# A change to a kernel

A Trainium2 kernel in Tile. Each change is traced through the code before it is run; then its result is given, and at the end why.

## The inputs

From the reference program:

~~~python
D_MODEL = 1024
BATCH = 1
SEQ = 512
DEPTH = 1
GRID_W = 64
CTX_LEN = 256
H_RET = 4
RET_DK = 128
RET_DV = 128
RET_W = H_RET * RET_DV
H_GDN = 4
GDN_DK = 128
GDN_DV = 128
GDN_W = H_GDN * GDN_DV
SHORT_CONV = 3
CHUNK = 128
ROPE_BASE = 10000.0
N_STATE = 2 * RET_W + 2 * GDN_W + 4 * H_GDN
N_QUERY = 2 * RET_W + 2 * GDN_W + 2 * D_MODEL
N_IN = N_STATE + N_QUERY
N_EXPERTS = 64
TOP_K = 8
N_GROUPS = 8
TOPK_GROUPS = 4
D_EXPERT = 256
D_SHARED = 256
ROUTED_SCALE = 2.5
EXPERT_BLOCK = 128
EPS = 1e-6
D_MIX = D_MODEL
CONV_CH = D_MIX // 2
CONV_WIDTH = 31
N_HEADS = 8
HEAD_DIM = (D_MIX - CONV_CH) // N_HEADS
ATTN_W = N_HEADS * HEAD_DIM
NA_ROWS = 8
NA_COLS = 16
QB_W = 16
KB_W = 32
N_EXPERTS_2 = 16
D_EXPERT_2 = 2048
EC_FACTOR = 2
N_MOD = 6
NEG_INF = -1e30
W_IN_COLS = 2 * CONV_CH + 3 * ATTN_W
_drawn_inputs = setup_inputs
def setup_inputs(seed=0):
    out = dict(first_inputs(seed))
    for name, value in second_inputs(seed + 1).items():
        if name != "x":
            out[name + "_2"] = value
    return out
def setup_inputs(seed=0):
    import zlib
    import numpy as np
    out = dict(_drawn_inputs(seed))
    spreads = {}
    factors = {'norm_mix_post': 3.65,
     'norm_ffn_post': 5.486,
     'ret_gn_w': 4.362,
     'gdn_norm_w': 4.1,
     'ctx_2': 3.268,
     'b_mod_2': 4.5,
     'norm_mix_g_2': 8.0,
     'conv_b_2': 8.0,
     'conv_ln_g_2': 8.0,
     'conv_ln_b_2': 8.0,
     'rpb_2': 8.0,
     'norm_ffn_g_2': 8.0}
    for name, (base, spread) in spreads.items():
        noise = np.random.default_rng([zlib.crc32(name.encode()), seed]).standard_normal(out[name].shape)
        drawn = base * np.exp(spread * noise) if base else spread * noise
        out[name] = jnp.asarray(drawn.astype(out[name].dtype))
    for name, factor in factors.items():
        out[name] = (out[name] * factor).astype(out[name].dtype)
    return out
~~~

## The kernel

This version passes the check below. Parts that the changes do not touch are left out, as marked.

~~~python
import math
from contextlib import ExitStack
from types import SimpleNamespace
import numpy as np
import concourse.bass as bass
import concourse.tile as tile
from concourse import mybir
from concourse._compat import with_exitstack
F32 = mybir.dt.float32
F32R = mybir.dt.float32r
BF = mybir.dt.bfloat16
I32 = mybir.dt.int32
U32 = mybir.dt.uint32
AF = mybir.ActivationFunctionType
OP = mybir.AluOpType
# ... lines 16 to 18 left out
P = 128
D = 1024
ND = 8
NX = 512
NC_ = 256
NT = 768
# ... lines 25 to 39 stand in the diff
    sq = np.zeros((N_SQ, 128, 128), np.float32)
    sq[C_ID] = p == f
    sq[C_UI] = p <= f
# ... lines 43 to 51 stand in the diff
    inv = (10000.0 ** (-np.arange(32, dtype=np.float32) / np.float32(32))).astype(np.float32)
    ang = np.concatenate([(tok // 64).astype(np.float32)[:, None] * inv,
                          (tok % 64).astype(np.float32)[:, None] * inv], axis=-1)
    cos = np.cos(ang).astype(np.float32).reshape(4, 128, 64).transpose(1, 0, 2).reshape(128, 256)
    sin = np.sin(ang).astype(np.float32)
    sin = np.concatenate([-sin, sin], axis=-1).reshape(4, 128, 128).transpose(1, 0, 2).reshape(128, 512)
    i = np.arange(128, dtype=np.float32)
    pos = np.zeros((128, 8), np.float32)
    pos[:, 0] = 127 - i
    pos[:, 1] = i
    pos[:, 2] = i + 1
    pos[:, 3] = 128 - i
    pos[:, 4] = 128.0
    pos[:, 5] = i
    nm = np.zeros((128, 4, 32), np.float32)
    for n in range(4):
        b0 = min(max(16 * n - 8, 0), 32)
        for q in range(128):
            gp, r, c8 = q // 64, (q // 8) % 8, q % 8
            qc = 16 * n + 8 * gp + c8
            c0 = min(max(qc - 8, 0), 48)
            for w in range(32):
                kc = b0 + w
# ... lines 75 to 89 stand in the diff
        self.nc = tc.nc
        self.cp = ctx.enter_context(tc.tile_pool(name="cp", bufs=1))
        self.wp = ctx.enter_context(tc.tile_pool(name="wp", bufs=NW))
        self.up = ctx.enter_context(tc.tile_pool(name="up", bufs=1))
        self.pp = ctx.enter_context(tc.tile_pool(name="pp", bufs=8, space=PSUM))
        self.dp = ctx.enter_context(tc.tile_pool(name="dp", bufs=1, space=DRAM))
        self.uid = 0
        self.chains = []
    def nm(self, s):
        self.uid += 1
        return f"{s}_{self.uid}"
    @staticmethod
    def shaped(v, shape):
        if len(shape) == 2:
            return v.rearrange("p (a b) -> p a b", a=shape[0])
        if len(shape) == 3:
            return v.rearrange("p (a b c) -> p a b c", a=shape[0], b=shape[1])
        if len(shape) == 4:
            return v.rearrange("p (a b c d) -> p a b c d", a=shape[0], b=shape[1], c=shape[2])
        return v
    def ps(self, *shape):
        t = self.pp.tile([P, 512], F32, tag="b", name=self.nm("ps"))
        if not shape:
            return t
        return self.shaped(t[:, :int(np.prod(shape))], shape)
    def u(self, *shape, dt=F32, parts=P, name="u"):
        n = int(np.prod(shape))
        words = (n + 1) // 2 if dt == BF else n
        for tag, size, bufs in CLASSES:
            if words <= size:
                break
        else:
            raise ValueError(shape)
        t = self.up.tile([P, size * (2 if dt == BF else 1)], dt, tag=tag, bufs=bufs, name=self.nm(name))
        return self.shaped(t[:parts, :n], shape)
    def wload(self, src):
        t = self.wp.tile([P, 2048], F32, tag="w", name=self.nm("w"))
        n = int(np.prod(src.shape[1:]))
        v = self.shaped(t[:, :n], tuple(src.shape[1:]))
        self.nc.sync.dma_start(v, src)
        return v
    def wrows(self, name, r0, n):
        return self.wload(self.a[name][r0:r0 + n * P].rearrange("(k p) f -> p k f", p=P))
    def wcols(self, name, c0, n):
        return self.wload(self.a[name][:, c0:c0 + n].rearrange("(k p) f -> p k f", p=P))
# ... lines 135 to 138 left out
    def rsqrt(self, x, n, name="rs"):
# ... lines 140 to 147 left out
        nc.vector.tensor_mul(t, t, x)
        c = self.u(n, name="rqc")
        nc.vector.tensor_scalar(c, t, 0.375, -1.25, op0=OP.mult, op1=OP.add)
# ... lines 151 to 156 stand in the diff
            self.nc.tensor.matmul(ps, l, r, start=(i == 0), stop=(i == n - 1))
    def transposes(self, ps, srcs, parts=P):
        for i, s in enumerate(srcs):
            self.nc.tensor.transpose(ps[:, i], s, self.ident[:parts, :parts])
    def start(self, *gens):
        self.chains += gens
# ... lines 163 to 169 left out
    def dense(self, ps, pairs, every=2):
        n = len(pairs)
        for i, (l, r) in enumerate(pairs):
            self.nc.tensor.matmul(ps, l, r, start=(i == 0), stop=(i == n - 1))
            if i % every == every - 1:
                self.tick()
    def setup(self):
        nc, cp, a = self.nc, self.cp, self.a
        rows = self.u(P, name="rows")
        nc.scalar.dma_start(rows, a["rows"])
        self.cst = cp.tile([P, O_END], F32, name="cst")
# ... lines 181 to 188 stand in the diff
        self.col = cp.tile([P, P], F32, name="col")
        nc.vector.tensor_copy(self.col, pt[:, 0])
        bc = cp.tile([P, 24], F32, name="bc24")
        nc.scalar.dma_start(bc, a["heads"].rearrange("(o f) -> o f", o=1).to_broadcast([P, 24]))
# ... lines 193 to 199 stand in the diff
        nc.scalar.activation(e, src, AF.Exp, scale=-1.0)
        nc.vector.tensor_scalar(e, e, 1.0, None, op0=OP.add)
        nc.vector.reciprocal(e, e)
        nc.vector.tensor_mul(cm[:, :, 0:2], src.rearrange("p (r k) -> p k r", r=2),
                             e.rearrange("p (r k) -> p k r", r=2))
        return cm
    def mod_part(self, w, b, cm, mcol, bk, pause):
# ... lines 207 to 209 left out
        for g in range(4):
            for r in range(2):
# ... lines 212 to 219 stand in the diff
            for _ in range(pause):
                yield
        nc.vector.tensor_add(brow, brow, ps)
        yield
        pt = self.ps(4, P)
        self.transposes(pt, [brow[:, j * P:(j + 1) * P] for j in range(4)])
        yield
        dst = mcol.rearrange("p (b g j) r -> p b g j r", b=3, g=4)[:, bk]
        for r in range(2):
            nc.vector.tensor_copy(dst[:, :, :, r], pt.rearrange("p j (g q) -> p g j q", g=4)[:, :, :, r])
    def bcast_row(self, cols, name):
        nc = self.nc
        dst = self.u(D, name=name)
        for h in range(2):
# ... lines 234 to 238 left out
            nc.scalar.copy(dst[:, h * 512:(h + 1) * 512], ps.rearrange("p a b -> p (a b)"))
# ... lines 240 to 244 left out
    def rms_stats(self, tiles):
        nc, n = self.nc, len(tiles)
        ss = self.u(n, name="ss")
        for t, x in enumerate(tiles):
# ... lines 249 to 252 left out
    def mod_cols(self, gcol, mcol, which_sc, r, tag):
        A = self.cp.tile([P, ND], F32, name="A" + tag)
        self.nc.vector.scalar_tensor_tensor(A, mcol[:, which_sc * 8:which_sc * 8 + 8, r], 1.0, gcol,
                                            op0=OP.add, op1=OP.mult)
        return A
    def normed_T(self, tiles, A, B, name, perm=False):
        return self.feat_T(self.normed(tiles), A, B, name, perm)
    def normed(self, tiles):
        nc = self.nc
        rs = self.rms_stats(tiles)
        xs = []
        for t, x in enumerate(tiles):
            y = self.u(D, name="xs")
# ... lines 266 to 274 stand in the diff
        views, big = [], None
        for k in range(ND):
            if k % per == 0:
                big = self.u(per, n * P, name=name)
            pt = self.ps(n, P)
            self.transposes(pt, [x[:, k * P:(k + 1) * P] for x in xs])
            dst, src = big[:, k % per], pt.rearrange("p t f -> p (t f)")
            if perm:
                src = src.rearrange("p (r m c) -> p r m c", m=8, c=8)
                dst = dst.rearrange("p (m r c) -> p r m c", m=8, c=8)
            nc.vector.tensor_scalar(dst, src, A[:, k:k + 1], B[:, k:k + 1], op0=OP.mult, op1=OP.add)
            views.append(big[:, k % per])
        return views
# ... lines 288 to 293 stand in the diff
            nc.scalar.dma_start(ct[t], a["ctx"][t * P:(t + 1) * P])
        for t in range(4):
            nc.scalar.dma_start(xt[t], a["x"][t * P:(t + 1) * P])
        cm = self.silu_cols(R_C, "1")
# ... lines 298 to 310 stand in the diff
        self.gsp = self.dp.tile([16, P, NX], F32, name="gsp")
        self.start(self.later_mods(cm))
        self.gates_ab()
        gs = [SimpleNamespace(p=p, k=0, v=0, q=0, z=[]) for p in range(2)]
        for g in gs:
            self.gdn_feats(g)
# ... lines 317 to 328 stand in the diff
        yield from self.ret_consts()
        for bk in (1, 2):
            yield from self.mod_part("w_mod", "b_mod", cm, self.mcol, bk, 2)
        cm2 = self.silu_cols(R_C2, "2")
# ... lines 333 to 353 stand in the diff
        nc, cp = self.nc, self.cp
        yield
        pt = self.ps(6, 16)
        self.transposes(pt, [sb[:, t * P:(t + 1) * P] for t in range(6)], 16)
        yield
        new = lambda n: cp.tile([P, 6, 8], F32, name=n)
        z, t1 = self.u(6, 8), self.u(6, 8)
        be, la, g, gl, eg, egl, et, neg = [new(n) for n in ("be", "la", "g", "gl", "eg", "egl", "et", "neg")]
        bc = [P, 6, 8]
        nc.vector.tensor_add(z, pt[:, :, 0:8], self.dtb[:, None, :].to_broadcast(bc))
        nc.scalar.activation(be, pt[:, :, 8:16], AF.Exp, scale=-1.0)
        nc.vector.tensor_scalar(be, be, 1.0, None, op0=OP.add)
# ... lines 366 to 369 left out
        nc.scalar.activation(t1, t1, AF.Exp)
# ... lines 371 to 374 left out
        nc.scalar.activation(ea, self.alog, AF.Exp)
# ... lines 376 to 379 left out
        for i, c in enumerate((C_UI, C_LI, C_ONE)):
            nc.tensor.matmul(pv[:, i], self.sq(c), la, start=True, stop=True)
# ... lines 382 to 386 left out
        nc.scalar.activation(eg, g, AF.Exp)
        nc.scalar.activation(egl, gl, AF.Exp)
        nc.scalar.activation(et, t1, AF.Exp)
# ... lines 390 to 394 left out
    def gdn_feats(self, g):
        p = g.p
        g.Kx, g.Kc, g.kTx, g.kTc = [self.u(2, n, P, name="gK") for n in (4, 2)] + \
# ... lines 398 to 416 stand in the diff
        ts = []
        for ps, n in parts:
            t = self.u(n, name="cvt")
            nc.scalar.activation(t, ps, AF.Copy, scale=taps[1])
            nc.vector.scalar_tensor_tensor(t[:, 1:n], ps[:, 0:n - 1], taps[0], t[:, 1:n], op0=OP.mult, op1=OP.add)
            nc.vector.scalar_tensor_tensor(t[:, 0:n - 1], ps[:, 1:n], taps[2], t[:, 0:n - 1], op0=OP.mult, op1=OP.add)
            ts.append(t)
        yield
        ths = []
        for t, (_, n) in zip(ts, parts):
            th = self.u(n, name="cvh")
            nc.scalar.activation(th, t, AF.Tanh, scale=0.5)
            ths.append(th)
        yield
        for t, th in zip(ts, ths):
            nc.vector.scalar_tensor_tensor(t, th, 1.0, t, op0=OP.add, op1=OP.mult)
        yield
        return ts
    def to_rows(self, ts, dsts, scale=1.0):
        pts = []
        for t, d in zip(ts, dsts):
            n = d.shape[1]
            pt = self.ps(n, P)
            self.transposes(pt, [t[:, i * P:(i + 1) * P] for i in range(n)])
            pts.append(pt)
        yield
        for pt, d in zip(pts, dsts):
# ... lines 444 to 470 left out
        for pt, d in zip(pts, dsts):
            self.nc.scalar.copy(d, pt.rearrange("p a b -> p (a b)"))
        yield
    def gdn_k(self, g, j, px, pc):
        ts = yield from self.conv_silu([(px, NX), (pc, NC_)], 4 + 2 * g.p + j)
# ... lines 476 to 483 left out
    def gdn_v(self, g, j, px, pc):
        ts = yield from self.conv_silu([(px, NX), (pc, NC_)], 8 + 2 * g.p + j)
        yield from self.to_rows(ts, [g.Vx[:, j], g.Vc[:, j]], 0.5)
        g.v += 1
    def gdn_q(self, g, j, px):
        nc = self.nc
        ts = yield from self.conv_silu([(px, NX)], 2 * g.p + j)
        qn, qT = self.u(4, P, name="qn"), self.u(NX, name="qT")
        yield from self.to_rows(ts, [qn])
        yield from self.unit_rows([qn], RSQ_DK)
        yield from self.to_cols([qn], [qT])
        if j == 0:
            g.qs = [self.u(2, 4, P, name="qs") for _ in range(2)]
        while g.k < 2:
            yield
        pq = self.ps(4, P)
        for n in range(4):
            nc.tensor.matmul(pq[:, n], g.kT(j, n), qT[:, n * P:(n + 1) * P], start=True, stop=True)
        yield
        for d in range(2):
            q = g.QE[d][:, 4 * j:4 * j + 4]
            nc.vector.tensor_mul(q, q, pq)
        yield
        for d in range(2):
            c = 4 * d + 2 * g.p + j
            qw = self.u(4, P, name="qw")
            nc.vector.tensor_mul(qw, qn, self.eg[:, 0:4, c:c + 1].to_broadcast([P, 4, P]))
            yield
            yield from self.to_cols([qw], [g.qs[d][:, j].rearrange("p a b -> p (a b)")])
        g.q += 1
# ... lines 514 to 582 left out
    def gdn_scan(self, g):
# ... lines 584 to 595 left out
        for step in range(6):
# ... lines 597 to 629 left out
            if step < 5:
                p3 = self.ps(4, P)
                for i, (d, h) in enumerate(ch):
                    nc.tensor.matmul(p3[:, i], g.Kt(h, n_(d)), vt[d, h], start=True, stop=True)
            if step > 1:
                p4 = self.ps(4, P)
                for i, (d, h) in enumerate(ch):
# ... lines 637 to 640 left out
            if step < 5:
                for i, (d, h) in enumerate(ch):
# ... lines 643 to 648 left out
            if step > 1:
                for d in range(2):
                    n = n_(d)
                    dst = o.rearrange("p (h n) f -> p h n f", h=2)[:, :, n]
                    if n in started:
                        nc.vector.tensor_add(dst, dst, p4[:, 2 * d:2 * d + 2])
                    else:
# ... lines 656 to 667 stand in the diff
    def gated(self, g, on, br, c0):
        nc = self.nc
        while len(g.z) < 2:
            yield
        self.yT[br][g.p] = self.u(2, NX, name="yT")
        for j in range(2):
            pt = self.ps(4, P)
            self.transposes(pt, [on[:, j * 4 + n] for n in range(4)])
            yield
            nc.vector.scalar_tensor_tensor(self.yT[br][g.p][:, j], pt.rearrange("p a b -> p (a b)"),
# ... lines 678 to 690 stand in the diff
        Ad = self.u(32, 32, name="Ad")
        nc.gpsimd.memset(Ad[:, 24:], 0.0)
        for i in range(4):
            for d in range(2):
                nc.gpsimd.tensor_copy(Ad[q(i), 8 * d:8 * d + 8], Lx[d][q(i), :, q(i)])
                nc.scalar.copy(Ad[q(i), 16 + 4 * d:20 + 4 * d], Lc[d][q(i), :, q(i)])
# ... lines 697 to 700 left out
        for _ in range(3):
# ... lines 702 to 717 left out
        def part(Ls, nI, d, b0, out):
# ... lines 719 to 723 left out
            src = Uc if d == 0 else Tc
# ... lines 725 to 733 left out
            for i in range(nI):
                for m in range(2):
                    lo, hi = q(2 * m), q(2 * m + 1)
# ... lines 737 to 744 left out
            for i in range(nI):
                s = b0 + i
                for m in range(2):
                    lo, hi = q(2 * m), q(2 * m + 1)
# ... lines 749 to 771 left out
            nc.scalar.copy(Pd[64:128], p3[64:128])
# ... lines 773 to 789 left out
        live = []
        while parts or live:
            if parts:
                live.append(parts.pop(0))
            live = [x for x in live if next(x, self) is not self]
# ... lines 795 to 816 stand in the diff
        b, c = self.u(2, 2, 64, name="rpb"), self.u(2, 2, 64, name="rpc")
        nc.vector.tensor_mul(c, pv, self.cos[:, t, None, None, :].to_broadcast([P, 2, 2, 64]))
        for r in range(2):
            nc.vector.tensor_mul(b[:, :, r], pv[:, :, 1 - r], self.sin[:, t, r:r + 1, :].to_broadcast([P, 2, 64]))
        nc.gpsimd.tensor_add(dst, c.rearrange("p h r f -> p h (r f)"), b.rearrange("p h r f -> p h (r f)"))
    def ret_feats(self, r):
        nc, p = self.nc, r.p
        r.Kx, r.Kc = self.u(2, 4, P, name="rKx"), self.u(2, 2, P, name="rKc")
        r.Vx, r.Vc = self.u(2, 4, P, name="rVx"), self.u(2, 2, P, name="rVc")
# ... lines 826 to 837 stand in the diff
                else:
                    self.rope(ps, t, (r.Kx if what == "k" else r.Qx)[:, :, t])
    def ret_chain(self, r):
# ... lines 841 to 846 left out
        for h in range(2):
# ... lines 848 to 853 left out
            for i in range(0, 5, 2):
                ns = [[order[d][j] for j in range(i, min(i + 2, 5))] for d in range(2)]
                vws = []
                for d in range(2):
                    for n in ns[d]:
                        vw = self.u(P, name="vw")
                        nc.vector.tensor_scalar(vw, r.Vt(h, n), self.rw[:, 0, 4 * d + hh:][:, :1], None, op0=OP.mult)
                        vws.append(vw)
# ... lines 862 to 920 left out
        for dt_ in range(8):
# ... lines 922 to 934 left out
    def phase_b(self):
        nc, a, cp, mcol, mT = self.nc, self.a, self.cp, self.mcol, self.mT
# ... lines 937 to 945 left out
        A = self.mod_cols(self.col[:, R_GFFN:R_GFFN + 8], mcol, 4, 0, "f1")
# ... lines 947 to 949 left out
        for t in range(4):
            pm = []
# ... lines 952 to 965 left out
        for e in range(NE + 2):
            if e == 0:
                self.ex_T(st[0])
            if e + 2 <= NE:
                i = (e + 2) % 4
                if e + 2 == NE:
                    idx, sw = self.over_slots(self.xk[:, 0])
# ... lines 973 to 977 left out
            if e < NE:
                wg, wu = [self.wload(a[n][e].rearrange("(k p) f -> p k f", p=P)) for n in ("w_gate", "w_up")]
# ... lines 980 to 991 left out
            if e > 0:
                self.ex_down(st.pop(e - 1))
            self.tick()
            if e == NE - 12:
                self.start(self.ctx2_rows())
            if e == NE - 4:
                gb = self.load_bcast("norm_ffn_post")
                G = self.bcast_row(mcol[:, 40:48, 0], "G2")
                nc.gpsimd.tensor_mul(G, G, gb)
        wkv = [self.wcols("w_in_2", 1536 + 256 * i, 256) for i in range(4)]
        self.overflow()
        ys = [self.u(D, name="moe") for _ in range(4)]
        for t in range(4):
            nc.sync.dma_start(ys[t], self.acc[t * P:(t + 1) * P])
            self.dump("moe1", ys[t], slice(t * P, t * P + P))
        self.x2 = self.x1
# ... lines 1008 to 1010 left out
        self.ctx2_kv(wkv)
        self.kv_done = True
        self.drain()
    def to_mixer(self, ys, G):
        nc, mcol = self.nc, self.mcol2
        st = []
        for p in range(2):
# ... lines 1018 to 1020 left out
            st.append(ss)
        for p in range(2):
            nc.vector.tensor_scalar(st[p], st[p], 1.0 / D, EPS, op0=OP.mult, op1=OP.add)
            rs, ss = self.rsqrt(st[p], 2), self.u(2, name="ss")
            for i in range(2):
# ... lines 1026 to 1028 left out
                self.dump("x2", x, slice((2 * p + i) * P, (2 * p + i) * P + P))
# ... lines 1030 to 1045 left out
    def to_experts(self, t, pm, G, Ar, Br, hT):
# ... lines 1047 to 1055 left out
        for hf in range(2):
            h = slice(hf * 512, hf * 512 + 512)
            nc.vector.scalar_tensor_tensor(mix[:, h], pm[hf], rs, G[:, h], op0=OP.mult, op1=OP.mult)
# ... lines 1059 to 1065 left out
        self.dump("h2", mix, slice(t * P, t * P + P))
        yield
        for i in range(2):
            pt = self.ps(4, P)
            self.transposes(pt, [mix[:, k * P:(k + 1) * P] for k in range(4 * i, 4 * i + 4)])
            if i == 0:
                nc.scalar.copy(hT[:, 0:4], pt)
# ... lines 1073 to 1076 left out
        ps = self.ps()
        lg = ps[:, :NE]
        self.acc_mm(lg, [(hT[:, k], self.wr[:, k]) for k in range(ND)])
        yield
        yield from self.route(t, lg)
# ... lines 1082 to 1096 stand in the diff
        nc.scalar.dma_start(self.wr, a["w_router"].rearrange("(k p) e -> p k e", p=P))
        self.rbias = self.u(NE, name="rbias")
        nc.scalar.dma_start(self.rbias, a["router_bias"].to_broadcast([P, NE]))
        mk = self.mk = self.u(2, P, dt=BF, name="mk")
# ... lines 1101 to 1109 stand in the diff
        nc.vector.memset(self.aux[:, :, :, 2], 1.0)
        self.iota4 = self.sq(C_IOTA)[:, None, :].to_broadcast([P, 4, P])
        self.cnt = cp.tile([NE, 1], F32, name="cnt")
        self.pcnt = None
        self.ready = self.routed = 0
    def route(self, t, lg):
        nc = self.nc
        sc, bi, sel = [self.u(NE, name=n) for n in ("rsc", "rbi", "rsel")]
        nc.scalar.activation(sc, lg, AF.Exp, scale=-1.0)
# ... lines 1119 to 1131 left out
        ls8 = self.cst[:, O_LS8:O_LS8 + 64].rearrange("p (g j) -> p g j", g=8)
# ... lines 1133 to 1137 left out
        nc.vector.tensor_reduce(keep, gt, axis=AX.X, op=OP.add)
# ... lines 1139 to 1151 left out
        wts, ws = self.wts[:, t], self.u(1, name="ws")
        nc.vector.tensor_mul(wts, sc, sel)
        nc.vector.tensor_reduce(ws, wts, axis=AX.X, op=OP.add)
        nc.vector.reciprocal(ws, ws)
        nc.vector.tensor_scalar(wts, wts, ws, 2.5, op0=OP.mult, op1=OP.mult)
        yield
        pm = self.pm[:, t]
# ... lines 1159 to 1181 left out
        for _ in self.slots_steps(e0):
# ... lines 1183 to 1185 left out
        ps, G = self.ps(4, 6), []
# ... lines 1187 to 1196 left out
    def first(self, st):
# ... lines 1198 to 1202 left out
    def load_down(self, src):
        ts = [self.u(D, name="wd") for _ in range(2)]
# ... lines 1205 to 1225 left out
            s["ps"] = self.ps(2, FE)
# ... lines 1227 to 1230 left out
            nc.vector.tensor_mul(h, h, s["ps"][:, 1])
    def ex_hT(self, s):
        pt = self.ps(2, P)
# ... lines 1234 to 1271 left out
    def over_plan(self):
        nc, a = self.nc, self.a
        pT, wT = self.u(NX, parts=NE, name="pmT"), self.u(NX, parts=NE, name="wT")
        for src, dst in ((self.pm, pT), (self.wts, wT)):
# ... lines 1276 to 1281 left out
        pc = self.ps()
# ... lines 1283 to 1288 left out
        nc.vector.tensor_reduce(ex, ge, axis=AX.X, op=OP.add)
        yield
        pe = self.ps()
        nc.tensor.matmul(pe[:NE, 0:1], self.sq(C_US)[:NE, :NE], ex, start=True, stop=True)
# ... lines 1293 to 1295 left out
        self.nX = self.cp.tile([1, 1], I32, name="nX")
        nc.vector.tensor_scalar(self.nX, pe[0:1, 1:2], -1.0, 0.0, op0=OP.add, op1=OP.max)
        iox = self.sq(C_IOTA)[:NE, 0:XB]
        M = self.u(3, XB, parts=NE, name="ovM")
        vs = []
        for b in range(3):
# ... lines 1302 to 1304 left out
            lo = float(CAP * (b + 1))
            m, m2 = self.u(NX, parts=NE, name="ovm"), self.u(NX, parts=NE, name="ovm2")
            nc.vector.tensor_scalar(m, pT, lo, None, op0=OP.is_ge)
            nc.vector.tensor_scalar(m2, pT, lo + CAP, None, op0=OP.is_lt)
            nc.vector.tensor_mul(m, m, m2)
            v, wv = self.u(NX, parts=NE, name="ovv"), self.u(NX, parts=NE, name="ovw")
            nc.vector.scalar_tensor_tensor(v, pT, 1.0 - lo, m, op0=OP.add, op1=OP.mult)
            nc.vector.tensor_mul(wv, wT, m)
            vs.append((v, wv))
            yield
        px, pw = self.ps(4, XB), self.ps(4, XB)
        for t in range(4):
# ... lines 1317 to 1323 stand in the diff
        yield
        ef, ei = self.u(XB, parts=1, name="eidf"), self.cp.tile([1, XB], I32, name="eid")
        self.xe = ei
        pe3 = pe[0:1, 32:32 + 3 * XB].rearrange("p (b x) -> p x b", b=3)
        nc.vector.tensor_reduce(ef, pe3, axis=AX.X, op=OP.add)
        nc.vector.tensor_copy(ei, ef)
        self.xkd = self.dp.tile([XB, P, 8], F32, name="xkd")
        self.xed = self.dp.tile([XB, 1], I32, name="eidd")
        nc.scalar.dma_start(self.xkd.rearrange("x p t -> p x t"), xk)
        nc.scalar.dma_start(self.xed.rearrange("x o -> o x"), ei)
    def over_weights(self, e):
        a = self.a
        wg, wu = [self.wload(a[m][bass.ds(e, 1)].rearrange("o (k p) f -> p (o k) f", p=P)) for m in ("w_gate", "w_up")]
        return wg, wu, self.load_down(a["w_down"][bass.ds(e, 1)].rearrange("o r f -> (o r) f"))
    def over_slots(self, k8):
        nc = self.nc
        aux, r = self.u(4, 1, 6, dt=BF, name="oaux"), self.u(4, 1, name="ores")
        nc.vector.tensor_copy(aux[:, :, 0, 0:3], self.aux[:, :, 0, 0:3])
        self.w_parts(aux, k8[:, 4:8].rearrange("p (t o) -> p t o", o=1), r)
        G = self.u(4, P, dt=BF, name="G")
        nc.vector.tensor_tensor(G, self.iota4, k8[:, 0:4, None].to_broadcast([P, 4, P]), op=OP.is_equal)
        ps = self.ps(1, 6)
        self.acc_mm(ps[:, 0], [(G[:, t], aux[:, t, 0]) for t in range(4)])
# ... lines 1347 to 1364 left out
    def ctx2_rows(self):
        nc, a, cp = self.nc, self.a, self.cp
        ct = [self.u(D, name="ct2") for _ in range(2)]
        for t in range(2):
            nc.scalar.dma_start(ct[t], a["ctx_2"][t * P:(t + 1) * P])
        gm, mcol = self.col[:, R_GMIX2:R_GMIX2 + 8], self.mcol2
        self.A2x = self.mod_cols(gm, mcol, 1, 0, "x2")
        Ac = self.mod_cols(gm, mcol, 1, 1, "c2")
# ... lines 1373 to 1380 left out
        pt = self.ps(1, P)
        self.transposes(pt, [crow])
        nc.scalar.copy(self.cw, pt[:, 0])
    def ctx2_kv(self, w):
        nc, hc = self.nc, self.hc2
# ... lines 1386 to 1396 left out
    def phase_c(self):
        nc, a = self.nc, self.a
        mcol = self.mcol2
# ... lines 1400 to 1433 left out
        for ct in range(4):
# ... lines 1435 to 1459 left out
        for ct in range(4):
# ... lines 1461 to 1498 left out
        for _ in half(0):
            pass
        return (qT, kT, ((Vt[0], Vt[1]), (Vb[0], Vb[1]), (Vb[1], Vb[2]), (Vt[2], Vt[3]))), half(1)
    def attention(self, qkv, dense, fill):
# ... lines 1503 to 1507 left out
        st, bts, pos, sums = {}, {}, {}, {}
        def bias(hd):
# ... lines 1510 to 1585 left out
        for _ in fill:
            pass
    def phase_d(self):
        nc, cp, mcol = self.nc, self.cp, self.mcol2
# ... lines 1590 to 1596 left out
        A = self.mod_cols(self.col[:, R_GFFN2:R_GFFN2 + 8], mcol, 4, 0, "f2")
# ... lines 1598 to 1618 left out
        for e in range(NE2):
            nxt = (lambda: self.expert2_in(e + 1, hs)) if e + 1 < NE2 else (lambda: None)
# ... lines 1621 to 1623 left out
        dst, ps = self.u(512, name=name), self.ps(4, P)
# ... lines 1625 to 1632 left out
    def afford(self, t, pm, G, Ar, Br, h, w, aff):
# ... lines 1634 to 1659 left out
        ps = self.ps()
        lg = ps[:, :NE2]
# ... lines 1662 to 1664 left out
        nc.vector.tensor_reduce(mx, lg, axis=AX.X, op=OP.max, negate=True)
        nc.scalar.activation(af, lg, AF.Exp, bias=mx, accum_out=sm)
# ... lines 1667 to 1671 left out
    def rank2(self, cur):
        nc, cp = self.nc, self.cp
# ... lines 1674 to 1680 left out
        pt = self.ps(4, NE2)
# ... lines 1682 to 1691 left out
    def expert2_in(self, e, hs):
# ... lines 1693 to 1697 left out
        px = self.ps()
# ... lines 1699 to 1704 left out
        pt = self.ps(4, P)
# ... lines 1706 to 1717 left out
        pt = self.ps(4, P)
# ... lines 1719 to 1721 left out
    def load2(self, src):
# ... lines 1723 to 1728 left out
        ts = [self.u(1024, name="wu") for _ in range(2)]
# ... lines 1730 to 1752 left out
        py = self.ps()
# ... lines 1754 to 1797 left out
def layout(inputs):
    f = lambda n: np.ascontiguousarray(np.asarray(inputs[n]))
    d = {}
    for n in ("w_mod", "w_in", "w_ret_out", "w_gdn_out", "w_o", "w_router", "w_gate", "w_up", "w_down",
              "w_sh_gate", "w_sh_up", "w_sh_down", "w_mod_2", "w_in_2", "w_out_2", "w_router_2",
# ... lines 1803 to 1811 left out
    rows = np.concatenate([v.reshape(-1, 128) for v in r], axis=0)
    d["rows"] = np.concatenate([rows, np.zeros((128 - rows.shape[0], 128), np.float32)], axis=0)
    d["heads"] = np.concatenate([f("ret_log_decay").ravel(), f("gdn_a_log").ravel(), f("gdn_dt_bias").ravel()])
    cw = f("conv_w_2")[0].reshape(124, 128)
    d["conv_rows"] = np.concatenate([cw, np.zeros((4, 128), np.float32)], axis=0)
    q = np.arange(128)
    m, r, c = np.arange(6)[:, None, None], np.arange(8)[None, :, None], np.arange(8)[None, None, :]
# ... lines 1819 to 1825 stand in the diff
    from concourse.bass_utils import run_bass_kernel_spmd
    nc = bacc.Bacc("TRN2", target_bir_lowering=False, num_devices=1)
    arrays = {f"in_{k}": v for k, v in layout(inputs).items()}
    a = {k[3:]: nc.dram_tensor(k, v.shape, F32, kind="ExternalInput").ap() for k, v in arrays.items()}
# ... lines 1830 to 1833 left out
    return r.results[0]["out_0"].reshape(1, NX, D)
~~~

## The check

Each version is built for the chip and then run in the instruction-level simulator with its race detector on. The run must end, and the outputs must be finite and agree with the reference within bounds. A version can fail by a data race, a semaphore race, a deadlock, NaN or inf, wrong values, a read of memory that it has not written, or a refusal by the build. The simulator fills memory that was never written with NaN and refuses most reads of bytes that still belong to an earlier tile. Tile gives a tile its slot at its first write; tiles of one tag take their slots in the order in which the code first writes them, while other ready work may be reordered; a deadlock over slots is found when the kernel is built.

## Change 1, to the kernel above

~~~diff
--- before.py
+++ after.py
@@ -25,15 +25,14 @@
 EPS = 1e-6
 DK = 128
 RSQ_DK = DK ** -0.5
-C_ID, C_UI, C_LI, C_US, C_LS, C_DF, C_DB, C_SEL, C_ONE, C_IOTA = range(10)
-N_SQ = 10
-O_COS = N_SQ * 128
-O_SIN = O_COS + 4 * 64
-O_POS = O_SIN + 4 * 128
+C_ID, C_UI, C_LI, C_US, C_LS, C_ONE, C_IOTA = range(7)
+N_SQ = 7
+O_POS = N_SQ * 128
 O_NM = O_POS + 8
 O_LS8 = O_NM + 4 * 32
 O_TOK = O_LS8 + 64
 O_END = O_TOK + 4
+O_COS, O_SIN, O_DF, O_DB = 0, 4 * 64, 4 * 64 + 4 * 128, 4 * 64 + 5 * 128
 def make_consts():
     p = np.arange(128)[:, None]
     f = np.arange(128)[None, :]
@@ -43,9 +42,6 @@
     sq[C_LI] = p >= f
     sq[C_US] = p < f
     sq[C_LS] = p > f
-    sq[C_DF] = np.maximum(f - p, 0)
-    sq[C_DB] = np.maximum(p - f, 0)
-    sq[C_SEL] = (p % 32 == 0) & (f >= 0)
     sq[C_ONE] = 1.0
     sq[C_IOTA] = f + 0 * p
     tok = np.arange(NX)
@@ -75,15 +71,16 @@
                 nm[q, n, w] = 0.0 if c0 <= kc < c0 + 16 else -1e30
     ls8 = np.broadcast_to(np.tril(np.ones((8, 8), np.float32), -1).reshape(1, 64), (128, 64))
     tok = i[:, None] + 128.0 * np.arange(4, dtype=np.float32)[None]
-    return np.concatenate([sq.transpose(1, 0, 2).reshape(128, N_SQ * 128), cos, sin, pos,
-                           nm.reshape(128, 128), ls8, tok], axis=1).astype(np.float32)
+    kept = np.concatenate([sq.transpose(1, 0, 2).reshape(128, N_SQ * 128), pos, nm.reshape(128, 128), ls8, tok], axis=1)
+    first = np.concatenate([cos, sin, np.maximum(f - p, 0), np.maximum(p - f, 0)], axis=1)
+    return kept.astype(np.float32), first.astype(np.float32)
 R_C, R_CC, R_GMIX, R_GFFN, R_CONV, R_RGN, R_GGN = 0, 8, 16, 24, 32, 68, 72
 R_C2, R_CC2, R_GMIX2, R_GFFN2, R_CB2, R_LNG, R_LNB = 76, 84, 92, 100, 108, 112, 116
 NE, FE, CAP, XB = 64, 256, 128, 32
 NE2, FE2, CAP2 = 16, 2048, 64
 BIG = float(1 << 20)
-NW = 6
-CLASSES = (("z", 64, 27), ("s", 128, 24), ("u1", 256, 6), ("u2", 512, 12), ("u4", 1024, 22))
+NW = 4
+CLASSES = (("z", 64, 12), ("s", 128, 24), ("u1", 256, 8), ("u2", 512, 12), ("u4", 1024, 30))
 class K:
     def __init__(self, ctx, tc, a, out, dbg, stop):
         self.ctx, self.tc, self.a, self.out, self.dbg, self.stop = ctx, tc, a, out, dbg or {}, stop
@@ -151,6 +148,14 @@
         nc.vector.tensor_mul(c, c, t)
         nc.vector.scalar_tensor_tensor(y, c, 1.875, y, op0=OP.add, op1=OP.mult)
         return y
+    def split(self, x, shape, lo=None, name="sp"):
+        hi, low = self.u(*shape, dt=F32R, name=name + "h"), self.u(*shape, dt=F32R, name=name + "l")
+        self.nc.scalar.copy(hi, x)
+        (lo or self.nc.vector).tensor_sub(low, x, hi.bitcast(F32))
+        return hi, low
+    @staticmethod
+    def three(l, r):
+        return [(l[0], r[0]), (l[1], r[0]), (l[0], r[1])]
     def acc_mm(self, ps, pairs):
         n = len(pairs)
         for i, (l, r) in enumerate(pairs):
@@ -181,8 +186,6 @@
         nc.scalar.dma_start(self.cst, a["consts"])
         self.sq = lambda i: self.cst[:, i * 128:(i + 1) * 128]
         self.ident, self.ones = self.sq(C_ID), self.sq(C_ONE)
-        self.cos = self.cst[:, O_COS:O_SIN].rearrange("p (t f) -> p t f", t=4)
-        self.sin = self.cst[:, O_SIN:O_POS].rearrange("p (t r f) -> p t r f", t=4, r=2)
         self.pos = self.cst[:, O_POS:O_NM]
         pt = self.ps(1, P)
         self.transposes(pt, [rows])
@@ -193,7 +196,7 @@
         self.lg, self.alog, self.dtb = bc[:, 0:8], bc[:, 8:16], bc[:, 16:24]
     def silu_cols(self, r0, tag):
         nc = self.nc
-        cm = self.cp.tile([P, ND, 32], F32, name="cm" + tag)
+        cm = self.u(ND, 32, name="cm" + tag)
         nc.gpsimd.memset(cm, 0.0)
         src = self.col[:, r0:r0 + 16]
         e = self.u(16, name="sce")
@@ -212,8 +215,10 @@
                 nc.scalar.dma_start(brow[32 * g + r:32 * g + r + 1],
                                     self.a[b].rearrange("(c f) -> c f", f=512)[4 * bk + g:4 * bk + g + 1])
         ps = self.ps()
+        load = lambda k: self.wload(self.a[w][k * P:(k + 1) * P, bk * 2048:(bk + 1) * 2048])
+        nxt = load(0)
         for k in range(ND):
-            wt = self.wload(self.a[w][k * P:(k + 1) * P, bk * 2048:(bk + 1) * 2048])
+            wt, nxt = nxt, load(k + 1) if k + 1 < ND else None
             for g in range(4):
                 nc.tensor.matmul(ps[32 * g:32 * g + 32, :], cm[:, k, :], wt[:, g * 512:(g + 1) * 512],
                                  start=(k == 0), stop=(k == ND - 1), tile_position=(0, 32 * g))
@@ -266,9 +271,18 @@
             nc.vector.tensor_scalar(y, x, rs[:, t:t + 1], None, op0=OP.mult)
             xs.append(y)
         return xs
-    def scale_T(self, views, A, B):
-        for k, v in enumerate(views):
-            self.nc.vector.tensor_scalar(v, v, A[:, k:k + 1], B[:, k:k + 1], op0=OP.mult, op1=OP.add)
+    def split_T(self, tiles, per, A, B, name):
+        nc, out = self.nc, []
+        n = 1024 // per
+        for i, big in enumerate(tiles):
+            hi, lo = self.u(per, n, dt=F32R, name=name + "h"), self.u(per, n, dt=F32R, name=name + "l")
+            for j in range(per):
+                k = per * i + j
+                nc.scalar.activation(hi[:, j], big[:, j], AF.Identity, scale=A[:, k:k + 1], bias=B[:, k:k + 1])
+                nc.vector.tensor_scalar(big[:, j], big[:, j], A[:, k:k + 1], B[:, k:k + 1], op0=OP.mult, op1=OP.add)
+            nc.vector.tensor_sub(lo, big, hi.bitcast(F32))
+            out += [(hi[:, j], lo[:, j]) for j in range(per)]
+        return out
     def feat_T(self, xs, A, B, name, perm=False):
         nc, n = self.nc, len(xs)
         per = 1024 // (n * P)
@@ -288,6 +302,7 @@
     def phase_a(self):
         nc, a, cp = self.nc, self.a, self.cp
         self.setup()
+        self.w_stream()
         xt = [self.u(D, name="xt") for _ in range(4)]
         ct = [self.u(D, name="ct") for _ in range(2)]
         for t in range(2):
@@ -298,13 +313,14 @@
         mcol = self.mcol = cp.tile([P, 48, 2], F32, name="mcol1")
         for _ in self.mod_part("w_mod", "b_mod", cm, mcol, 0, 0):
             pass
-        self.hc = self.plain_T(self.normed(ct), "hc")
-        self.hx = self.plain_T(self.normed(xt), "hx")
+        hc = self.plain_T(self.normed(ct), "hc")
+        hx = self.plain_T(self.normed(xt), "hx")
         gm = self.col[:, R_GMIX:R_GMIX + 8]
         Ax = self.mod_cols(gm, mcol, 1, 0, "x1")
         Ac = self.mod_cols(gm, mcol, 1, 1, "c1")
-        self.scale_T(self.hx, Ax, mcol[:, 0:8, 0])
-        self.scale_T(self.hc, Ac, mcol[:, 0:8, 1])
+        self.hx = self.split_T(hx, 2, Ax, mcol[:, 0:8, 0], "hx")
+        self.hc = self.split_T(hc, 4, Ac, mcol[:, 0:8, 1], "hc")
+        del hx, hc
         self.ghalf = cp.tile([P, 8], F32, name="ghalf")
         nc.vector.tensor_scalar(self.ghalf, self.col[:, R_RGN:R_RGN + 8], 0.5, None, op0=OP.mult)
         self.yT = [[None, None], [None, None]]
@@ -317,12 +333,12 @@
             self.start(self.gdn_chain(g))
             for i in range(8):
                 self.gate_spill(8 * g.p + i)
-            self.out_gate(g, 3600)
+            self.out_gate(g)
         rs = [SimpleNamespace(p=p, z=[]) for p in range(2)]
         for r in rs:
             self.ret_feats(r)
             self.start(self.ret_chain(r))
-            self.out_gate(r, 2576)
+            self.out_gate(r)
         self.mT = self.mix_out()
     def later_mods(self, cm):
         nc = self.nc
@@ -333,21 +349,56 @@
         mcol = self.mcol2 = self.cp.tile([P, 48, 2], F32, name="mcol2")
         for bk in range(3):
             yield from self.mod_part("w_mod_2", "b_mod_2", cm2, mcol, bk, 2)
+    def w_stream(self):
+        tiles = [(2048, "a")]
+        for p in range(2):
+            tiles += [(c + 256 * p, "c") for c in (1024, 1536, 3088)]
+            tiles += [(4112 + 1024 * b + 256 * (2 * p + i), "c") for i in range(2) for b in range(2)]
+            tiles += [(3600 + 256 * p, "c")]
+        for p in range(2):
+            tiles += [(c + 256 * p, "r") for c in (0, 512, 2064)] + [(2576 + 256 * p, "c")]
+        self.w_tiles, self.w_raw, self.w_ready = tiles, {}, {}
+        self.w_groups = [(i, j) for i, (_, m) in enumerate(tiles) for j in {"a": (0,), "c": (0, 1), "r": (2,)}[m]]
+        self.w_at = 0
+    def w_fetch(self, i):
+        if i < len(self.w_tiles) and i not in self.w_raw:
+            c, m = self.w_tiles[i]
+            self.w_raw[i] = self.wcols("w_in", c, P if m == "a" else 256)
+    def w_split(self, n, wait):
+        for _ in range(wait):
+            yield
+        if n < len(self.w_groups) and n not in self.w_ready:
+            i, j = self.w_groups[n]
+            self.w_fetch(i)
+            w, res = self.w_raw[i], self.w_ready.setdefault(n, [])
+            for h in (range(2) if j == 2 else (0,)):
+                src = w[:, 4 * h:4 * h + 4] if j == 2 else w[:, :, j * P:(j + 1) * P]
+                res.append(self.split(src, (4, 256) if j == 2 else (ND, P), self.nc.gpsimd, "ws"))
+                yield
+    def w_next(self):
+        n = self.w_at
+        self.w_at += 1
+        for _ in self.w_split(n, 0):
+            pass
+        self.w_fetch(self.w_groups[n][0] + 1)
+        self.start(self.w_split(n + 1, 2))
+        return self.w_ready.pop(n)
     def proj_T(self, w, j, x, ps):
         self.acc_mm(ps, [(w[:, k, j * P:(j + 1) * P], x[k]) for k in range(ND)])
     def feat(self, w, j, x, n):
         ps = self.ps()[:, :n]
         self.dense(ps, [(w[:, k, j * P:(j + 1) * P], x[k]) for k in range(ND)], 2 if n == NX else 4)
         return ps
+    def feat3(self, w, x, n):
+        ps = self.ps()[:, :n]
+        self.dense(ps, sum([self.three((w[0][:, k], w[1][:, k]), x[k]) for k in range(ND)], []), 6 if n == NX else 12)
+        return ps
     def gates_ab(self):
         nc = self.nc
-        w = self.u(ND, 16, name="wab")
-        nc.scalar.dma_start(w, self.a["w_in"][:, 2048:2064].rearrange("(k p) f -> p k f", p=P))
+        w = self.w_next()[0]
         sb = self.u(NT, parts=16, name="abT")
         for off, n, x in ((0, NX, self.hx), (NX, NC_, self.hc)):
-            ps = self.ps()
-            self.acc_mm(ps[:16, :n], [(w[:, k, :], x[k]) for k in range(ND)])
-            nc.scalar.copy(sb[:, off:off + n], ps[:16, :n])
+            nc.scalar.copy(sb[:, off:off + n], self.feat3(w, x, n)[:16])
         self.la = None
         self.start(self.gate_cols(sb))
     def gate_cols(self, sb):
@@ -398,19 +449,18 @@
                                    [self.u(2, n, name="gkT") for n in (NX, NC_)]
         g.kT = lambda h, n: g.kTx[:, h, n * P:(n + 1) * P] if n < 4 else g.kTc[:, h, (n - 4) * P:(n - 3) * P]
         g.Kt = lambda h, n: g.Kx[:, h, n] if n < 4 else g.Kc[:, h, n - 4]
-        w = self.wcols("w_in", 1024 + 256 * p, 256)
         for j in range(2):
-            px, pc = self.feat(w, j, self.hx, NX), self.feat(w, j, self.hc, NC_)
+            w = self.w_next()[0]
+            px, pc = self.feat3(w, self.hx, NX), self.feat3(w, self.hc, NC_)
             self.start(self.gdn_k(g, j, px, pc))
         g.Vx, g.Vc = self.u(2, 4, P, name="gV"), self.u(2, 2, P, name="gV")
         g.Vt = lambda h, n: g.Vx[:, h, n] if n < 4 else g.Vc[:, h, n - 4]
-        w = self.wcols("w_in", 1536 + 256 * p, 256)
         for j in range(2):
-            px, pc = self.feat(w, j, self.hx, NX), self.feat(w, j, self.hc, NC_)
+            w = self.w_next()[0]
+            px, pc = self.feat3(w, self.hx, NX), self.feat3(w, self.hc, NC_)
             self.start(self.gdn_v(g, j, px, pc))
-        w = self.wcols("w_in", 3088 + 256 * p, 256)
         for j in range(2):
-            self.start(self.gdn_q(g, j, self.feat(w, j, self.hx, NX)))
+            self.start(self.gdn_q(g, j, self.feat3(self.w_next()[0], self.hx, NX)))
     def conv_silu(self, parts, ct):
         nc = self.nc
         taps = [self.col[:, R_CONV + 12 * i + ct:][:, :1] for i in range(3)]
@@ -656,12 +706,11 @@
                         started.add(n)
                         nc.scalar.copy(dst, p4[:, 2 * d:2 * d + 2])
             yield
-    def out_gate(self, g, c0):
-        nc = self.nc
-        w = self.wcols("w_in", c0 + 256 * g.p, 256)
+    def out_gate(self, g):
+        nc = self.nc
         gz = self.u(2, NX, name="gz")
         for j in range(2):
-            ps = self.feat(w, j, self.hx, NX)
+            ps = self.feat3(self.w_next()[0], self.hx, NX)
             nc.scalar.activation(gz[:, j], ps, AF.Tanh, scale=0.5)
             nc.vector.scalar_tensor_tensor(gz[:, j], gz[:, j], 1.0, ps, op0=OP.add, op1=OP.mult)
             g.z.append(gz[:, j])
@@ -678,13 +727,11 @@
                                            self.ghalf[:, c0 + 2 * g.p + j:][:, :1], g.z[j], op0=OP.mult, op1=OP.mult)
     def gate_spill(self, i):
         nc = self.nc
-        dt_, br = i // 2, i % 2
-        if i % 4 == 0:
-            self.wgate = [self.wcols("w_in", 4112 + 1024 * b + 256 * (dt_ // 2), 256) for b in range(2)]
-        ps = self.feat(self.wgate[br], dt_ % 2, self.hx, NX)
+        dt_, br = 2 * (i // 4) + i % 2, (i // 2) % 2
+        ps = self.feat3(self.w_next()[0], self.hx, NX)
         t = self.u(NX, name="gsp")
         nc.scalar.activation(t, ps, AF.Tanh, scale=0.5)
-        nc.gpsimd.dma_start(self.gsp[i], t)
+        nc.gpsimd.dma_start(self.gsp[2 * dt_ + br], t)
     def gdn_inverse(self, g):
         nc, Lx, Lc = self.nc, g.Lx, g.Lc
         q = lambda i: slice(32 * i, 32 * i + 32)
@@ -795,22 +842,29 @@
             yield
     def ret_consts(self):
         nc, cp = self.nc, self.cp
-        self.Dm = cp.tile([P, 4, P], F32, name="Dm")
+        c1 = self.u(1024, name="cst1")
+        nc.scalar.dma_start(c1, self.a["consts1"])
+        yield
+        yield
+        self.cos = c1[:, O_COS:O_SIN].rearrange("p (t f) -> p t f", t=4)
+        self.sin = c1[:, O_SIN:O_DF].rearrange("p (t r f) -> p t r f", t=4, r=2)
+        Dm = self.u(4, P, name="Dm")
         for h in range(4):
             tmp = self.u(P, name="dmt")
-            nc.scalar.activation(self.Dm[:, h], self.sq(C_DF), AF.Exp, scale=self.lg[:, h:h + 1])
-            nc.gpsimd.tensor_mul(self.Dm[:, h], self.Dm[:, h], self.sq(C_UI))
-            nc.scalar.activation(tmp, self.sq(C_DB), AF.Exp, scale=self.lg[:, 4 + h:5 + h])
+            nc.scalar.activation(Dm[:, h], c1[:, O_DF:O_DB], AF.Exp, scale=self.lg[:, h:h + 1])
+            nc.gpsimd.tensor_mul(Dm[:, h], Dm[:, h], self.sq(C_UI))
+            nc.scalar.activation(tmp, c1[:, O_DB:], AF.Exp, scale=self.lg[:, 4 + h:5 + h])
             nc.gpsimd.tensor_mul(tmp, tmp, self.sq(C_LI))
-            nc.gpsimd.tensor_add(self.Dm[:, h], self.Dm[:, h], tmp)
-            yield
-        nc.gpsimd.tensor_scalar(self.Dm, self.Dm, RSQ_DK, None, op0=OP.mult)
+            nc.gpsimd.tensor_add(Dm[:, h], Dm[:, h], tmp)
+            yield
+        nc.gpsimd.tensor_scalar(Dm, Dm, RSQ_DK, None, op0=OP.mult)
         self.rw = cp.tile([P, 3, 8], F32, name="rw")
         for d in range(2):
             s = slice(4 * d, 4 * d + 4)
             for i, pc in enumerate((d, 2 + d, 4)):
                 nc.scalar.activation(self.rw[:, i, s], self.lg[:, s], AF.Exp, scale=self.pos[:, pc:pc + 1])
         nc.vector.tensor_scalar(self.rw[:, 0], self.rw[:, 0], RSQ_DK, None, op0=OP.mult)
+        self.Dm = Dm
     def rope(self, ps, t, dst):
         nc = self.nc
         pv = ps.rearrange("p (h r f) -> p h r f", h=2, r=2)
@@ -826,12 +880,14 @@
         r.Qx = self.u(2, 4, P, name="rQ")
         r.Kt = lambda h, n: r.Kx[:, h, n] if n < 4 else r.Kc[:, h, n - 4]
         r.Vt = lambda h, n: r.Vx[:, h, n] if n < 4 else r.Vc[:, h, n - 4]
-        for what, c0, ts in (("k", 0, 6), ("v", 512, 6), ("q", 2064, 4)):
-            w = self.wcols("w_in", c0 + 256 * p, 256)
+        for what, ts in (("k", 6), ("v", 6), ("q", 4)):
+            w = self.w_next()
             for t in range(ts):
                 x, o = (self.hx, t) if t < 4 else (self.hc, t - 4)
                 ps = self.ps()[:, :256]
-                self.dense(ps, [(x[k][:, o * P:(o + 1) * P], w[:, k, :]) for k in range(ND)], 4)
+                o = slice(o * P, o * P + P)
+                self.dense(ps, sum([self.three([v[:, o] for v in x[k]], [v[:, k % 4] for v in w[k // 4]])
+                                    for k in range(ND)], []), 12)
                 if what == "v" or t >= 4:
                     X, C = (r.Vx, r.Vc) if what == "v" else (r.Kx, r.Kc)
                     nc.scalar.copy(X[:, :, t] if t < 4 else C[:, :, t - 4], ps.rearrange("p (h e) -> p h e", h=2))
@@ -1082,15 +1138,14 @@
     def plain_T(self, xs, name):
         nc, n = self.nc, len(xs)
         per = 1024 // (n * P)
-        views, big = [], None
+        bigs = []
         for k in range(ND):
             if k % per == 0:
-                big = self.u(per, n * P, name=name)
+                bigs.append(self.u(per, n * P, name=name))
             pt = self.ps(n, P)
             self.transposes(pt, [x[:, k * P:(k + 1) * P] for x in xs])
-            nc.scalar.copy(big[:, k % per], pt.rearrange("p t f -> p (t f)"))
-            views.append(big[:, k % per])
-        return views
+            nc.scalar.copy(bigs[-1][:, k % per], pt.rearrange("p t f -> p (t f)"))
+        return bigs
     def route_setup(self):
         nc, cp, a = self.nc, self.cp, self.a
         self.wr = self.u(ND, NE, name="wr")
@@ -1101,9 +1156,8 @@
         nc.vector.tensor_copy(mk[:, 0], self.sq(C_US))
         nc.vector.memset(mk[:, 1], 1.0)
         self.selb = self.u(4, NE, dt=BF, name="selb")
-        self.pm = cp.tile([P, 4, NE], F32, name="pm")
-        self.wts = cp.tile([P, 4, NE], F32, name="wtsk")
-        self.aux = cp.tile([P, 4, NE, 6], BF, name="aux")
+        self.pm, self.wts = self.u(4, NE, name="pm"), self.u(4, NE, name="wtsk")
+        self.aux = self.u(4, NE, 6, dt=BF, name="aux")
         nc.vector.tensor_copy(self.aux[:, :, :, 0], self.pos[:, 5:6, None].to_broadcast([P, 4, NE]))
         for t in range(4):
             nc.vector.memset(self.aux[:, t, :, 1], float(P * t))
@@ -1317,7 +1371,7 @@
             self.acc_mm(px[:, t], [(vs[b][0][:, t * P:(t + 1) * P], M[:, b]) for b in range(3)])
             self.acc_mm(pw[:, t], [(vs[b][1][:, t * P:(t + 1) * P], M[:, b]) for b in range(3)])
         yield
-        xk = self.xk = self.cp.tile([P, XB, 8], F32, name="xk")
+        xk = self.xk = self.u(XB, 8, name="xk")
         nc.vector.tensor_scalar(xk[:, :, 0:4].rearrange("p x t -> p t x"), px, -1.0, None, op0=OP.add)
         nc.vector.tensor_copy(xk[:, :, 4:8].rearrange("p x t -> p t x"), pw)
         nc.tensor.matmul(pe[0:1, 32:32 + 3 * XB], self.pos[:NE, 5:6], M.rearrange("p b x -> p (b x)"), start=True, stop=True)
@@ -1819,7 +1873,7 @@
     dr = r - ((q // 8) % 8)[:, None, None, None] + 7 + 0 * (m + c)
     dc = np.clip(15 + 8 * (m - 2 - (q // 64)[:, None, None, None]) + c - (q % 8)[:, None, None, None] + 0 * r, 0, 30)
     d["rpbt"] = np.ascontiguousarray(f("rpb_2")[0][:, dr, dc].reshape(8, 128, 384))
-    d["consts"] = make_consts()
+    d["consts"], d["consts1"] = make_consts()
     return d
 def kernel(**inputs):
     import concourse.bacc as bacc
~~~

### Trace

1. Hunks in order.
 - Constants: `cst` shrinks to 7 squares plus tables. Cos, sin, DF and DB move to the array `consts1`.
 - Pools: `NW` 6 to 4, "z" 27 to 12, "u1" 6 to 8, "u4" 22 to 30.
 - New `split`, `three` (F32R hi/lo pairs).
 - `setup` drops the cos/sin views, and `cm` moves from `cp` to tag "u1".
 - `mod_part` prefetches one "w" tile.
 - `split_T` replaces `scale_T`, and `plain_T` returns whole tiles.
 - `phase_a` uses `w_stream`, `w_fetch`, `w_split`, `w_next`, `feat3`.
 - `gates_ab`, `gdn_feats`, `out_gate`, `gate_spill`, `ret_feats` take their weights from the stream.
 - `ret_consts` loads `c1` (u4), and `Dm` goes to u2.
 - `pm`, `wts`, `aux`, `xk` leave `cp` for `up`.
 - `layout` gives two constant arrays.

2. Constants. `O_POS` = 7*128 = 896 and `O_END` = 896+8+128+64+4 = 1100, equal to the width of `kept`. `first` is 256+512+128+128 = 1024 wide; `O_DF` = 768 and `O_DB` = 896 match. `a` is built from every key of `layout`, so `consts1` exists. `c1` is DMAed before its readers. `self.cos` is bound after two yields of a chain started before `gates_ab`; many dense calls lie before the first rope. This closes.

3. Space in bytes per partition.
 - Pools before: 48+6.75+12+6+24+88 = 184.75 KiB. After: 32+3+12+8+24+120 = 199 KiB. Growth is 14592.
 - `cp` loses 4608 (cst), 2048 (two cm), 2048 (Dm), 1024+1024 (pm, wts), 3072 (aux), 1024 (xk) = 14848.
 - The total falls by 256 bytes, so it fits where the passing kernel fitted.

4. F32R. `self.nc.scalar.copy(hi, x)` writes hi in F32R, and `tensor_sub(low, x, hi.bitcast(F32))` writes low in F32R. All operands are SBUF, so GpSimd may take the subtraction. Every matmul of `three` has both operands in F32R, and hi*hi + lo*hi + hi*lo leaves out only lo*lo. In `split_T`, per=2 gives n=512 and per=4 gives n=256. Scalar reads `big[:, j]` before vector overwrites it, an overlap that the tile tracker orders. Values look sound.

5. Stream order. Groups: 1 for "a"; per GDN pair 6+8+2 = 16, twice 32; per retention pair 3+2 = 5, twice 10; 43 in all. Calls: `gates_ab` 1, then (6 + 8 + 2)*2, then (3+2)*2 = 43. In `gate_spill`, i=0,1,2,3 gives (dt,br) = (0,0),(1,0),(0,1),(1,1), against tiles i0b0 j0, i0b0 j1, i0b1 j0, i0b1 j1. At i=15, dt=7 and br=1, column 4112+1024+256*3, j=1. The target `gsp[2 * dt_ + br]` keeps the old index. Closed. The "a" tile reads columns 2048 to 2175, inside w_in, and only rows `[:16]` of the result are kept.

6. Can `w_next` pop a half-filled list for an "r" group? The background split waits 2 nexts, does half 0 on the third and half 1 on the fourth. The preceding `feat3` has 24 matmuls with every=6, so it ticks at i=5, 11, 17, 23, four times. If a tick advances each chain once (its body is left out), both halves are in the list. Inside the retention features there are 12 or 8 ticks. Nothing printed breaks it.

7. "w" slots in phase A. The stream holds tile i (j=1 not yet split) and i+1, two tiles. `wt, nxt = nxt, load(k + 1)` in `mod_part` holds two. That is 4 of 4, so it fits exactly. `w_raw` never drops its entries, but a tile's release depends on its accessors.

8. "w" slots in phase B. Each expert takes `wg` and `wu`, two tiles, with two more possibly in flight. After the expert loop come the unchanged lines `wkv = [self.wcols("w_in_2", 1536 + 256 * i, 256) for i in range(4)]`, `self.overflow()`, then later `self.ctx2_kv(wkv)`. Each `wcols` of 256 columns is (8, 256) = 2048 words, one full "w" tile. So four tiles are first written before `overflow` and read only in `ctx2_kv`, after it.

9. Does `overflow` take "w" tiles? `over_weights` is `wg, wu = [self.wload(a[m][bass.ds(e, 1)]...` with a run-time expert index: two more "w" tiles for an overflow block. Its call site is in left-out lines, but the run-time index and the overflow slot helpers point to `overflow`. Count with the old `NW = 6`: 4 (wkv) + 2 (wg, wu) = 6, exactly enough. With `NW = 4`: wkv fills slots 0 to 3, and the wg that `overflow` loads finds none.

10. Could the readers of wkv run first and free a slot? Tile may reorder ready work, so the `ctx2_kv` matmuls could seem to pass the stalled load. They write PSUM tiles of tag "b", whose first writes keep code order. The PSUM tiles of the overflow expert come earlier in code and need its weights. If the overflow work stands under a run-time condition, that block is scheduled as a unit and offers no interleaving either. So wg waits for the release of wkv; that waits for the `ctx2_kv` matmuls; those wait behind overflow PSUM tiles that need wg. The cycle closes. Even if the first overflow block's weights were loaded inside the expert loop and consumed in `overflow`, 2+4 tiles would be live over 4 slots.

11. Other tags. "u4" gains 8 slots, while hx/hc hi and lo take 12 in place of 6, split weights 4 to 8, and `c1` 1. "z" falls to 12. The peaks lie in left-out lines and cannot be formed. Phase A's chains are a second, lesser slot risk of the same kind.

12. Weighing. Arithmetic, indices and space hold. The fault met first is over slots: four wkv tiles held across `overflow` with only four "w" buffers, a cycle to be expected at the build. The remaining doubt is the unprinted call site of `over_weights`. The forecast is a deadlock over slots of tag "w".

Verdict before the run: it deadlocks (chance of passing: 23 in 100).

### Result

The version deadlocked.

~~~text
DeadlockException: Deadlock detected!
Tile dg_3048_13678 (needed by I-13679, InstTensorScalarPtr from kernel.py::242) is waiting for a slot of tag 's' of pool 'up' (bufs=24); all of that tag's slots are held by dg_3018_13597, dg_3019_13600, dg_3020_13603, dg_3021_13606, dg_3023_13611, dg_3024_13614, dg_3025_13617, dg_3026_13620, dg_3029_13626, dg_3030_13629, dg_3031_13632, dg_3032_13635, dg_3034_13640, dg_3035_13643, dg_3036_13646, dg_3037_13649, dg_3040_13655, dg_3041_13658, dg_3042_13661, dg_3043_13664, dg_3045_13669, dg_3046_13672, dg_3047_13675, wr2_3015_13591.
Tile w_2629_11970 (needed by I-11945, BassTileLoopBlock from kernel.py::1405) is waiting for a slot of tag 'w' of pool 'wp' (bufs=4); all of that tag's slots are held by w_2623_11923, w_2624_11925, w_2625_11927, w_2626_11929.
If the tiles on a line above must be live at the same time, raise bufs= for their tag or give some of them another tag.
  line 1885, in kernel: with tile.TileContext(nc) as tc:
~~~

## Trying a fix

Steps 8 to 10 found it: `w_2623` to `w_2626` are the four `wkv` tiles, and `w_2629`, needed by a loop block, finds none of the 4 slots. The "s" line's `dg` tiles are numbered later and likely only queue behind that loop. A repair must load `wkv` after `overflow`.

~~~diff
--- before.py
+++ after.py
@@ -1055,5 +1055,4 @@
                 G = self.bcast_row(mcol[:, 40:48, 0], "G2")
                 nc.gpsimd.tensor_mul(G, G, gb)
-        wkv = [self.wcols("w_in_2", 1536 + 256 * i, 256) for i in range(4)]
         self.overflow()
         ys = [self.u(D, name="moe") for _ in range(4)]
@@ -1065,4 +1064,5 @@
         self.start(self.to_mixer(ys, G))
         self.kv_done = False
+        wkv = [self.wcols("w_in_2", 1536 + 256 * i, 256) for i in range(4)]
         self.ctx2_kv(wkv)
         self.kv_done = True
~~~

With the loads beside `ctx2_kv`, the overflow loop no longer meets the `wkv` tiles. It lived on 6 - 4 = 2 free slots before, and now has up to 4. The four loads then wait only for tiles whose readers come earlier. No space is added. The remaining risk is a later phase, in left-out lines, that holds more than four "w" tiles, or a value fault that the build failure hid; neither can be counted here. Chance of passing: 66 in 100.

The patched version passed the check.

The run confirms that the build and the simulator accept the four loads beside `ctx2_kv`; the patched version was not run on a chip. The patch cures the fault for the check and leaves `NW = 4`. It gives up the overlap of these loads with `overflow`. Going back to `NW = 6` is no way out here: by the sums of step 3 the pools without `cp` would take 199 + 16 = 215 KiB per partition, and the Trainium skill (SBUF — State Buffer) gives about 208 KiB as usable.

The paragraph before the run says that a repair must load `wkv` after `overflow`; that is stricter than the rule. It is enough that the "w" tiles held across the loop and those that the loop takes fit the 4 slots together. The "s" line needed no repair of its own: the patch leaves that tag at 24 slots, and the version passes.

That the loop of the message is the one of `overflow` is inferred. Its line 1405 lies in the left-out lines that follow `over_slots`, and the message shows only that the loop block needs at least one more "w" tile.

## Why change 1 failed

Slots are given at first write, in code order within a tag. A tile that is loaded ahead of a block and whose readers cannot run before that block stays held across it, so held plus taken must fit the tag's count. The demand is 4 + 2 = 6 "w" slots, if the left-out overflow takes one expert's `wg` and `wu`. Exactly these 6 slots protected the same lines before the change.

On a chip. The build stops while the instructions are being ordered, so no program exists and nothing reaches a chip.

The trace in hindsight. The verdict was right. Steps 8 and 9 decided it, and both hold: four "w" tiles held across `self.overflow()`, and a count that `NW = 4` cannot meet.

The space sum in step 3 recounts to growth 14592 against 14848 removed.

Step 9 rested on a left-out call site, and step 10 reasoned about an order of PSUM tiles that is not printed. The message settles the doubt that mattered, since a loop block waits while four tiles hold every "w" slot. Whether the PSUM order plays the part that step 10 gives it, no run shows.

The lesser slot risk in step 11 concerned "u4", "z" and phase A's chains. The message does not name those two tags, and the patched version keeps their counts and passes.

To carry over. When a change lowers a pool's buffer count, look through the whole kernel for tiles of that tag loaded ahead and held across a block that takes more of them. Compare held plus taken with the new count, in phases the change does not edit as well.
